# A change to a kernel

A Trainium2 kernel in raw Bass. Each change is traced through the code before it is run; then its result is given, and at the end why.

## The inputs

From the reference program:

~~~python
D_MODEL = 1024
BATCH = 1
SEQ = 2048
DEPTH = 1
HEAD_DIM = 64
ROPE_THETA = 10000.0
RMS_EPS = 1e-6
NEG_INF = -1e30
DIL_PAIRS = ((128, 1), (512, 4), (2048, 16))
DIL_HEADS = 4
DIL_TOTAL_HEADS = len(DIL_PAIRS) * DIL_HEADS
DIL_W = DIL_TOTAL_HEADS * HEAD_DIM
DIL_BLOCK = 64
SWA_Q_HEADS = 8
SWA_KV_HEADS = 2
SWA_WINDOW = 128
SWA_BLOCK = 128
SWA_QW = SWA_Q_HEADS * HEAD_DIM
SWA_KVW = SWA_KV_HEADS * HEAD_DIM
N_BRANCHES = 2
IN_SPLITS = tuple(int(v) for v in np.cumsum([DIL_W, DIL_W, DIL_W, SWA_QW, SWA_KVW, SWA_KVW, D_MODEL]))
IN_WIDTH = 3 * DIL_W + SWA_QW + 2 * SWA_KVW + N_BRANCHES * D_MODEL
MOE_GROUPS = 4
EXPERTS_PER_GROUP = 8
N_EXPERTS = MOE_GROUPS * EXPERTS_PER_GROUP
TOP_K = 2
D_EXPERT = 512
MOE_BLOCK = 128
N_MOD = 6
kernel_name = 'hybrid_dilated_swa_hmoe_adaln_encoder'
_drawn_inputs = setup_inputs
def setup_inputs(seed: int = 0) -> dict:
    key = jax.random.key(seed)
    ks = jax.random.split(key, 20)
    f32 = jnp.float32
    nrm = lambda k, shape, fan: jax.random.normal(k, shape, f32) * (fan ** -0.5)
    L, D = DEPTH, D_MODEL
    return {
        'x': jax.random.normal(ks[0], (BATCH, SEQ, D), f32),
        'c': jax.random.normal(ks[1], (BATCH, D), f32),
        'positions': jnp.broadcast_to(jnp.arange(SEQ, dtype=jnp.int32), (BATCH, SEQ)),
        'w_ada': nrm(ks[2], (L, D, N_MOD * D), D),
        'b_ada': 0.02 * jax.random.normal(ks[3], (L, N_MOD * D), f32),
        'g_mix': 1.0 + 0.05 * jax.random.normal(ks[4], (L, D), f32),
        'w_in': nrm(ks[5], (L, D, IN_WIDTH), D),
        'sink_logits': jax.random.normal(ks[6], (L, SWA_Q_HEADS), f32),
        'w_branch_a': nrm(ks[7], (L, DIL_HEADS * HEAD_DIM, D), DIL_HEADS * HEAD_DIM),
        'w_branch_b': nrm(ks[8], (L, SWA_QW, D), SWA_QW),
        'w_out': nrm(ks[9], (L, D, D), D),
        'g_ffn': 1.0 + 0.05 * jax.random.normal(ks[10], (L, D), f32),
        'w_group': nrm(ks[11], (L, D, MOE_GROUPS), D),
        'b_group': 0.01 * jax.random.normal(ks[12], (L, MOE_GROUPS), f32),
        'w_route': nrm(ks[13], (L, D, N_EXPERTS), D),
        'b_route': 0.01 * jax.random.normal(ks[14], (L, N_EXPERTS), f32),
        'w_expert_gate': nrm(ks[15], (L, N_EXPERTS, D, D_EXPERT), D),
        'w_expert_up': nrm(ks[16], (L, N_EXPERTS, D, D_EXPERT), D),
        'w_expert_down': nrm(ks[17], (L, N_EXPERTS, D_EXPERT, D), D_EXPERT),
        'g_final': 1.0 + 0.05 * jax.random.normal(ks[18], (D,), f32),
    }
def setup_inputs(seed=0):
    import zlib
    import numpy as np
    out = dict(_drawn_inputs(seed))
    spreads = {}
    factors = {'sink_logits': 8.0, 'b_group': 3.189, 'b_route': 3.824}
    for name, (base, spread) in spreads.items():
        noise = np.random.default_rng([zlib.crc32(name.encode()), seed]).standard_normal(out[name].shape)
        drawn = base * np.exp(spread * noise) if base else spread * noise
        out[name] = __import__('jax').numpy.asarray(drawn.astype(out[name].dtype))
    for name, factor in factors.items():
        out[name] = (out[name] * factor).astype(out[name].dtype)
    return out
~~~

## The kernel

This version passes the check below. Parts that the changes do not touch are left out, as marked.

~~~python
import numpy as np
import concourse.bass as bass
from concourse import mybir
from contextlib import ExitStack
F32 = mybir.dt.float32
F32R = mybir.dt.float32r
BF16 = mybir.dt.bfloat16
F16 = mybir.dt.float16
I32 = mybir.dt.int32
ALU = mybir.AluOpType
ACT = mybir.ActivationFunctionType
AX = mybir.AxisListType
ds = bass.ds
P = 128
# ... lines 15 to 18 left out
HD = 64
# ... lines 20 to 28 left out
E = 32
GROUPS = 4
# ... lines 31 to 34 left out
MAX_BLOCKS = SEQ * 2 // BLK + E
# ... lines 36 to 51 left out
XBUF = 3
# ... lines 53 to 58 left out
TILES_PER_GROUP = 2 * TT
PIECE = PASS_COLS // 2
SWA_T0 = 3 * TILES_PER_GROUP
STEPS = 4 * TILES_PER_GROUP
STAT = HD + 2
# ... lines 64 to 68 left out
def wait(eng, sem, n):
    if not (isinstance(n, int) and n <= 0):
        eng.wait_ge(sem, n)
class Chain:
    def __init__(self, eng, sem):
        self.eng, self.sem, self.n = eng, sem, 0
# ... lines 75 to 78 left out
    def join(self):
        wait(self.eng, self.sem, self.n)
# ... lines 81 to 90 left out
def body(nc, A, out, ctx):
# ... lines 92 to 111 left out
    ident = keep("ident", [P, P])
# ... lines 113 to 133 left out
    m2 = Plan(after_hT)
    w_raw = [m2(f"w_raw{c}", [P, PIECE]) for c in range(2)]
    w_hi_at = m2.at
    w_hi = m2("w_hi", [P, 2 * KD, PASS_COLS], F32R)
    first_pass_end = m2.at + KD * PASS_COLS * 4
    w_lo_at = m2.at
    w_lo = m2("w_lo", [P, 2 * KD, PASS_COLS], F32R)
    h_hi = [m2(f"h_hi{c}", [P, KD, P], F32R) for c in range(2)]
    h_lo = [m2(f"h_lo{c}", [P, KD, P], F32R) for c in range(2)]
    kT_dil = m2("kT_dil", [P, SEQ + 2 * HD])
    v_dil = m2("v_dil", [P, TT + 1, P])
    kT_swa_at = m2.at
    kT_swa = m2("kT_swa", [P, SEQ + 2 * P])
    v_swa = m2("v_swa", [P, TT + 2, HD])
    qk_raw = m2("qk_raw", [P, 320])
    qk_tmp = m2("qk_tmp", [P, 320])
    qk_rot = m2("qk_rot", [P, 320])
    qst = [m2(f"qst{c}", [P, 2, P]) for c in range(2)]
    e_sb = [m2(f"e_sb{u}", [P, 2, 384]) for u in range(2)]
    eT = m2("eT", [P, 2, 384])
    o_row = [[m2(f"o_row{c}{u}", [P, 2, STAT]) for u in range(2)] for c in range(2)]
# ... lines 155 to 164 stand in the diff
    late_gain = in_swa("late_gain", [1, CHUNK])
    m0 = Plan(first_pass_end)
    w_first = m0("w_first", [P, KD, PASS_COLS])
    wada = [m0(f"wada{r}", [P, KD // 2, CHUNK]) for r in range(WADA)]
    c_col = m0("c_col", [P, KD])
    bias_gain = m0("bias_gain", [P, 3 * KD])
    bias_col, gain_col = bias_gain[:, 0:2 * KD], bias_gain[:, 2 * KD:3 * KD]
# ... lines 172 to 255 left out
    both = ug("both", E, BF16)
# ... lines 257 to 309 left out
    bank = [ctx.enter_context(nc.psum_tensor(f"bank{i}", [P, 512], F32)) for i in range(3)]
    S_ps = ctx.enter_context(nc.psum_tensor("S_ps", [P, 2, 512], F32))
    E_ps = ctx.enter_context(nc.psum_tensor("E_ps", [P, 2, 512], F32))
    O_ps = ctx.enter_context(nc.psum_tensor("O_ps", [P, 512], F32))
    PS = [bank[0], bank[1], bank[2], S_ps[:, 0, :], S_ps[:, 1, :], E_ps[:, 0, :], E_ps[:, 1, :], O_ps]
    sems = {}
    def sem(name):
        if name not in sems:
            sems[name] = ctx.enter_context(nc.semaphore(name))
        return sems[name]
# ... lines 320 to 323 left out
    KEYS = (256, 256, P, 384)
# ... lines 325 to 338 left out
    def unit(g, T, u):
        return T if g < 3 else 2 * T - SWA_T0 + u
    def units(g):
        return (0,) if g < 3 else (0, 1)
# ... lines 343 to 355 left out
    Y_IN += [(f"o_out{c}1", 16 * (TILES_PER_GROUP // 2 + 1)) for c in range(2)]
    X1_IN = [(f"m_in{c}", 16 * (TT // 2 + 1)) for c in range(2)] + [(f"g_in{c}", 16 * (CHUNKS * KD + 1)) for c in range(2)]
    assert len(Y_IN) == TT
    def group_of(T):
        return min(max(T, 0) // TILES_PER_GROUP, 3)
# ... lines 361 to 367 left out
            return (T - after) // KD
        return None
    HALVES = (slice(0, KD // 2), slice(KD // 2, KD))
    def tile_src(g, T, ks):
        tok = first_token(g, tile_of(T))
        return hT[:, ks, ds(tok, P, step=dilation(g))]
    def schedule(eng, step):
# ... lines 375 to 382 stand in the diff
    MERGE_STEP = {1: 0, 2: 1, 4: 2, 5: 3}
    JOB_STEP = 2
    def job_of(q, tile, rows):
        m = max(m for m, job in enumerate(JOBS) if any(t == tile and r == rows for t, r, _ in job))
        return NJOBS * q + m + 1
    def job_bank(q, m):
        return (2, 3, 6, 7, 2, 3)[m] if q == 0 else 4 * (m % 2) + 2
    @block.sync
    def _(sp):
# ... lines 392 to 394 left out
        def ada_half(n):
            j, h = n // 2, n % 2
            wait(sp, sem("mod_added"), (KD // 2) * (n - WADA + 1))
            sp.dma_start(wada[n % WADA][:], wv[:, h * (KD // 2):(h + 1) * (KD // 2), j * CHUNK:(j + 1) * CHUNK]).then_inc(sem(f"slot_in{n % WADA}"), 16)
        def x_in_round(q):
            wait(sp, sem("xT_done"), KD * (q - XBUF + 1))
            sp.dma_start(x_round[q % XBUF][:], xv[:, ROUND * q:ROUND * (q + 1), :]).then_inc(sem(f"x_in{q % 2}"), 16)
        def late_in(m):
            wait(sp, sem("late_added"), m - 1)
            j, k = FIRST_MOD + m // KD, m % KD
            sp.dma_start(late_w[m % 2][:].rearrange("p (a n) -> p a n", a=1), wv[:, k:k + 1, j * CHUNK:(j + 1) * CHUNK]).then_inc(sem(f"late_in{m % 2}"), 16)
        def late_offsets_in(i):
            wait(sp, sem("late_rows"), i)
# ... lines 408 to 427 left out
        sp.dma_start(sink_bc[:], A["sink_logits"][0:1, :].broadcast_to([P, SWA_HEADS])).then_inc(sem("pos_in"), 16)
# ... lines 429 to 434 left out
        for h in range(2):
            rows = slice(h * (KD // 2), (h + 1) * (KD // 2))
# ... lines 437 to 442 left out
        def step(T, c, gs, loads):
            g = gs[4]
            if late_piece(T) is not None and T + 1 < LATE:
                late_in(T + 1)
            if late_piece(T) is not None and T % KD == KD // 2:
                late_offsets_in(T // KD)
            if late_due(T, 4) is not None:
                late_out(late_due(T, 4))
            if g is not None:
                S = T - 3
                s, t = (S // TT) % 2, tile_of(S)
                tok = first_token(g, t)
                for u in units(g):
                    sp.wait_ge(sem("o_done"), unit(g, S, u) + 1)
                    if g < 3:
                        d = dilation(g)
                        dst = o_dil[g:g + 1, ds(tok, P, step=d), ds(s * (2 * STAT), 2 * STAT)]
                        src = o_row[1 - c][u][:].rearrange("p h m -> p (h m)")
                        dst = dst.rearrange("a p m -> (a p) m")
                    else:
                        dst = o_swa[ds(tok, P), ds(s * 256 + u * 128, 128)].rearrange("p (h m) -> p h m", h=2)
                        src = o_row[1 - c][u][:, :, 0:HD]
                    sp.dma_start(dst, src).then_inc(sem(f"o_out{1 - c}{u}"), 16)
# ... lines 466 to 468 left out
        for c in range(2):
            sp.wait_ge(sem(f"o_out{c}0"), 16 * STEPS // 2)
            sp.wait_ge(sem(f"o_out{c}1"), 16 * TILES_PER_GROUP // 2)
        gv = A["w_gb"]
        def gate_piece(tile, j, last_use):
            wait(sp, sem("g_lo_ready"), last_use)
# ... lines 475 to 506 left out
        for k in range(KD):
            wait(sp, sem("wo_lo_ready"), k - 3)
# ... lines 509 to 513 left out
            if k == 3:
                sp.wait_ge(sem("rows_out"), 16 * LATE_CHUNKS)
                for n, (t, row) in enumerate(((gt1b, 2), (A2b, 4), (B2b, 3))):
                    sp.dma_start(t[:], rows_d[row:row + 1, :].broadcast_to([P, D])).then_inc(sem("rows_in"), 16)
# ... lines 518 to 539 left out
        sp.dma_start(r_bias[:], A["b_rt"][0:1, :].broadcast_to([P, GROUPS + E])).then_inc(sem("rows_in"), 16)
# ... lines 541 to 576 left out
        for t, row in ((gt2b, rows_d[5:6, :]), (gfb, A["g_final"].rearrange("(a n) -> a n", a=1))):
            sp.dma_start(t[:], row.broadcast_to([P, D])).then_inc(sem("rows_in"), 16)
# ... lines 579 to 591 left out
    def _(pool):
# ... lines 593 to 631 left out
        def scale_rows(q):
            pool.wait_ge(sem("rstd"), q + 1)
            for r in POOL_ROWS[q]:
                row = x_round[q % XBUF][:, r, :]
                nc.gpsimd.tensor_scalar(row, row, rstd1[:, ROUND * q + r:ROUND * q + r + 1], None, ALU.mult).then_inc(sem("xn_pool"), 1)
# ... lines 637 to 656 left out
        nc.gpsimd.memset(v_swa[:, TT + 1, :], 0.0).then_inc(sem("attn_consts"), 1)
# ... lines 658 to 696 left out
        total = pool.value_load(ends[0:1, E - 1:E], min_val=E, max_val=MAX_BLOCKS)
# ... lines 698 to 721 left out
        pool.wait_ge(sem("y_out"), 16 * total)
        pool.wait_ge(sem("xg_in"), 16 * (total + 2))
        pool.sem_inc(sem("experts_done"), 1)
        pool.wait_ge(sem("rows_in"), 112)
        for t in range(TT):
            if t not in LAST:
                pool.wait_ge(sem("normed"), t + 1)
                nc.gpsimd.tensor_tensor(yp[t][:, 0, :], yp[t][:, 0, :], gfb[:], ALU.mult).then_inc(sem("out_ready"), 1)
    @block.scalar
    def _(act):
        act.wait_ge(sem("c_in"), 16)
        nc.scalar.activation(c_sil[:], c_col[:], ACT.Silu).then_inc(sem("c_silu"), 1)
        def raise_tile(T, c, g):
            for ks in HALVES:
                nc.scalar.activation(h_hi[c][:, ks], tile_src(g, T, ks), ACT.Copy).then_inc(sem("h_hi_ready"), 1)
        def raise_piece(T, c):
# ... lines 738 to 741 left out
            nc.scalar.activation(w_hi[:, ds(k, 1), c * PIECE:(c + 1) * PIECE], raw, ACT.Copy).then_inc(sem("w_hi_ready"), 1)
        def squares(q):
            act.wait_ge(sem(f"x_in{q % 2}"), 16 * (q // 2 + 1))
            for r in range(ROUND):
                t = ROUND * q + r
                wait(act, sem("sumsq"), t)
                nc.scalar.activation(sq1[:], x_round[q % XBUF][:, r, :], ACT.Square, accum_out=ssq1[:, t:t + 1]).then_inc(sem("sumsq"), 1)
            act.wait_ge(sem("sumsq"), ROUND * (q + 1))
            at = slice(ROUND * q, ROUND * (q + 1))
            nc.scalar.activation(rms1[:, at], ssq1[:, at], ACT.Sqrt, bias=eps_col, scale=1.0 / D).then_inc(sem("rms"), 1)
        def scale_rows(q):
            act.wait_ge(sem("rstd"), q + 1)
            for r in range(ROUND):
                if r not in POOL_ROWS[q]:
                    row = x_round[q % XBUF][:, r, :]
                    nc.scalar.activation(row, row, ACT.Copy, scale=rstd1[:, ROUND * q + r:ROUND * q + r + 1]).then_inc(sem("xn_act"), 1)
# ... lines 758 to 762 left out
        def raise_first(i):
            act.wait_ge(sem(f"w_in{i // 2}"), 16)
            rows = slice(2 * i, 2 * i + 2)
            nc.scalar.activation(w_hi[:, rows, :], w_first[:, rows, :], ACT.Copy).then_inc(sem("w_hi_ready"), 4)
# ... lines 767 to 790 left out
        def take_projection(T, c, g):
            act.wait_ge(sem("proj_done"), T + 1)
            wait(act, sem("rot_done"), T)
            t = tile_of(T)
            src = bank[c]
            nq = 256 if g < 3 else 320
            nc.scalar.activation(qk_raw[:, 0:nq], src[:, 0:nq], ACT.Copy)
            if g == 2:
                last = nc.scalar.activation(v_dil[:, ds(t, 1), :], src[:, 256:384].rearrange("p (a m) -> p a m", a=1), ACT.Copy)
            elif g < 3:
                nc.scalar.activation(v_dil[HD:P, ds(t, 1), :], src[0:HD, 256:384].rearrange("p (a m) -> p a m", a=1), ACT.Copy)
                last = nc.scalar.activation(v_dil[0:HD, ds(t + 1, 1), :], src[HD:P, 256:384].rearrange("p (a m) -> p a m", a=1), ACT.Copy)
# ... lines 803 to 809 stand in the diff
                raise_piece(T, c)
            g2, g3 = gs[3], gs[4]
            def probs_T(u):
                n = unit(g3, T - 3, u)
                act.wait_ge(sem("eT_done"), n + 1)
                w = KEYS[g3]
                src = E_ps[:, 0, 0:2 * w] if g3 < 3 else E_ps[:, :, 0:384]
                if g3 < 3:
                    src = src.rearrange("p (h w) -> p h w", h=2)
                nc.scalar.activation(eT[:, :, 0:w], src, ACT.Copy).then_inc(sem("eT_ready"), 1)
            def exponentials(u):
                n = unit(g2, T - 2, u)
                act.wait_ge(sem("max_ready"), n + 1)
                w = KEYS[g2]
                row = o_row[c][u]
                for h in range(2):
                    last = nc.scalar.activation(e_sb[u][:, h, 0:w], e_sb[u][:, h, 0:w], ACT.Exp, bias=row[:, h, HD:HD + 1],
                                                scale=SCALE, accum_out=row[:, h, HD + 1:HD + 2])
                if g2 == 3:
                    last = nc.scalar.activation(esk[c][u][:], snk[c][u][:], ACT.Exp)
                last.then_inc(sem("exp_done"), 1)
# ... lines 831 to 836 stand in the diff
            if g2 is not None:
                for u in units(g2):
                    exponentials(u)
        schedule(act, step)
        def raise_gate(n, c):
            act.wait_ge(sem("gates_done"), n + 1)
            for j in range(2):
                act.wait_ge(sem(f"g_in{j}"), 16 * (n + 1))
                cols = slice(j * (GATE_COLS // 2), (j + 1) * (GATE_COLS // 2))
                nc.scalar.activation(g_hi[c][:, cols], g_raw[j][:], ACT.Copy).then_inc(sem("g_hi_ready"), 1)
        def raise_chunk(q, k, cc):
            nc.scalar.activation(x_hi[cc][:, ds(k, 1), :], hT[:, ds(k, 1), ds(q * CHUNK, CHUNK)], ACT.Copy).then_inc(sem("x_hi_ready"), 1)
        act.wait_ge(sem("o_done"), SWA_T0 + 2 * TILES_PER_GROUP)
# ... lines 850 to 852 left out
        def job_out(q, m):
# ... lines 854 to 861 left out
            nc.scalar.activation(dst, PS[job_bank(q, m)][:].rearrange("p (k s) -> p k s", k=dst.shape[1]), ACT.Copy).then_inc(sem("oT_ready"), 1)
        def raise_rows(q):
            act.wait_ge(sem("oT_ready"), NJOBS * (q + 1))
            act.wait_ge(sem("gates_done"), KD * q + 2)
            for b in range(3):
                nc.scalar.activation(o_hi[:, 2 * b:2 * b + 2, :], o_in[:, 2 * b:2 * b + 2, :], ACT.Copy).then_inc(sem("o_hi_ready"), 1)
# ... lines 868 to 904 left out
        def high_out(k):
            act.wait_ge(sem(f"slot_in{k % 4}"), 16 * (MOD_LOADS[k % 4] + k // 4 + 1))
            nc.scalar.activation(wo_hi[:, k, :], wo_raw[k % 4][:], ACT.Copy).then_inc(sem("wo_hi_ready"), 1)
        high_out(0)
        def high_tile(t, c, i):
            act.wait_ge(sem(f"m_in{c}"), 16 * (i + 1))
            wait(act, sem("y_done"), t - 1)
            nc.scalar.activation(m_hi[c][:], m_in[c][:], ACT.Copy).then_inc(sem("m_hi_ready"), 1)
# ... lines 913 to 944 left out
        def gate_up_high(e, k, slot, count):
            act.wait_ge(sem(f"ring_in{slot}"), count)
            nc.scalar.activation(gu[:, ds(gu_row(e, 0, k), 1), :], w_in[slot][:].rearrange("p (a n) -> p a n", a=1), ACT.Copy).then_inc(sem("gu_hi_ready"), 1)
        def next_expert_high(g, e, pieces):
            wait(act, sem("gu_done"), g)
            for j in pieces:
                gate_up_high(e + 1, j, j % RING, ring_count(e, j))
        def down_high(g, e, extra=0):
            wait(act, sem("down_done"), g)
            for k in range(KE):
                slot = (KD + k) % RING
                act.wait_ge(sem(f"ring_in{slot}"), ring_count(e, KD + k) - extra)
                nc.scalar.activation(dn_hi[:, k, :], w_in[slot][:], ACT.Copy).then_inc(sem("dn_hi_ready"), 1)
# ... lines 958 to 970 left out
        def block_head(g):
            act.wait_ge(sem("gu_done"), g + 1)
            wait(act, sem("hT_done"), g)
            nc.scalar.activation(hg[:], PS[0][:], ACT.Silu).then_inc(sem("silu_done"), 1)
            rows_T(g + 1)
        def block_tail(g):
# ... lines 977 to 979 left out
            nc.scalar.activation(h_hiT[:], PS[6][:].rearrange("p (k s) -> p k s", k=KE), ACT.Copy).then_inc(sem("hT_high"), 1)
# ... lines 981 to 985 left out
        total = act.value_load(ends[0:1, E - 1:E], min_val=E, max_val=MAX_BLOCKS)
# ... lines 987 to 1011 left out
        def weights_of(t):
            wait(act, sem("mixed"), t - MIXERS + 1)
# ... lines 1014 to 1021 left out
        def norm_rows(t):
            act.wait_ge(sem("rstd"), ROUNDS + TT + t + 1)
            nc.scalar.activation(yp[t][:, 0, :], yp[t][:, 0, :], ACT.Copy, scale=rstd3[:, t:t + 1]).then_inc(sem("normed"), 1)
# ... lines 1025 to 1034 left out
    def _(dve):
        ch = Chain(dve, sem("dve_chain"))
        link = lambda ins: (ch(ins), ch.join())
        def add_chunk(j):
            for k in range(KD):
# ... lines 1040 to 1042 left out
                wait(dve, sem("mod_added"), m)
                acc, w, by = mod_sum[j % 2][:], wada[n % WADA][:, k % (KD // 2), :], c_sil[:, k:k + 1]
                if k == 0:
                    wait(dve, sem("mod_mm"), j - 1)
# ... lines 1047 to 1056 left out
        def row_stats(q):
            dve.wait_ge(sem("rms"), q + 1)
            at = slice(ROUND * q, ROUND * (q + 1))
            nc.vector.reciprocal(rstd1[:, at], rms1[:, at]).then_inc(sem("rstd"), 1)
        def take_blocks(q):
            for k in range(0, KD, 2):
                dve.wait_ge(sem("xT_done"), KD * q + k + 1)
                nc.vector.tensor_scalar(hT[:, k, q * CHUNK:(q + 1) * CHUNK], turn_bank(KD * q + k), A1[:, k:k + 1], B1[:, k:k + 1], ALU.mult, ALU.add).then_inc(sem("h_all"), 1)
# ... lines 1065 to 1073 left out
        pf = pos_f[:].rearrange("p (t a) -> p t a", a=1).broadcast_to([P, 3 * TT, HALF])
        fr = invf[:].rearrange("p (a f) -> p a f", a=1).broadcast_to([P, 3 * TT, HALF])
        link(nc.vector.tensor_tensor(ang[:], pf, fr, ALU.mult))
        link(nc.vector.tensor_scalar(turn[:], ang[:], float(1 / (2 * np.pi)), MAGIC, ALU.mult, ALU.add))
        link(nc.vector.tensor_scalar(turn[:], turn[:], -MAGIC, None, ALU.add))
        for part in PI2:
            link(nc.vector.scalar_tensor_tensor(ang[:], turn[:], -part, ang[:], ALU.mult, ALU.add))
        dve.sem_inc(sem("turned"), 1)
        link(nc.vector.tensor_scalar(nsink[:], sink_bc[:], -1.0, None, ALU.mult))
# ... lines 1083 to 1097 left out
        def rotary(S, g):
            row = tile_of(S) + (0 if g == 3 else TT * g)
            nh = 4 if g < 3 else 5
            dve.wait_ge(sem("proj_evicted"), S + 1)
            wait(dve, sem("qkT_done"), S)
            cos_b = cos_t[:, ds(row, 1), :].broadcast_to([P, 2 * nh, HALF])
            sin_b = sin_t[:, ds(row, 1), :].broadcast_to([P, nh, HALF])
# ... lines 1105 to 1107 left out
            nc.vector.tensor_tensor(qk_rot[:, 0:nh * HD].rearrange("p (h m) -> p h m", m=HALF), raw.rearrange("p (h m) -> p h m", m=HALF), cos_b, ALU.mult)
            nc.vector.scalar_tensor_tensor(tmp4[:, :, 0:HALF], r4[:, :, HALF:HD], -1.0, sin_b, ALU.mult, ALU.mult)
            nc.vector.tensor_tensor(tmp4[:, :, HALF:HD], r4[:, :, 0:HALF], sin_b, ALU.mult).then_inc(sem("rot_parts"), 1)
            dve.wait_ge(sem("rot_parts"), S + 1)
            nc.vector.tensor_tensor(qk_rot[:, 0:nh * HD], qk_rot[:, 0:nh * HD], qk_tmp[:, 0:nh * HD], ALU.add).then_inc(sem("rot_done"), 1)
        def late_add(m):
            i, k = m // KD, m % KD
            dve.wait_ge(sem(f"late_in{m % 2}"), 16 * (m // 2 + 1))
            wait(dve, sem("late_added"), m)
            acc, w, by = late_sum[i % 2][:], late_w[m % 2][:], c_sil[:, k:k + 1]
            if k == 0:
                wait(dve, sem("late_mm"), i - 1)
                ins = nc.vector.tensor_scalar(acc, w, by, None, ALU.mult)
            else:
                ins = nc.vector.scalar_tensor_tensor(acc, w, by, acc, ALU.mult, ALU.add)
            ins.then_inc(sem("late_added"), 1)
        def late_take(i):
            j = FIRST_MOD + i
            dve.wait_ge(sem("late_mm"), i + 1)
            dve.wait_ge(sem("g_in"), 32 + 16 * (i + 1) + 16 * min(max(j - 7, 0), 2))
            wait(dve, sem("rows_out"), 16 * i)
            ins = nc.vector.tensor_tensor(late_row[:], PS[6][0:1, :], late_bias[:], ALU.add)
            if j // 2 == 4:
# ... lines 1131 to 1138 stand in the diff
                    rotary(S, g1)
                dve.wait_ge(sem("qkT_done"), S + 1)
                t = tile_of(S)
                q = qst[1 - c]
                tb = bank[2]
                for pair in range(1 if g1 < 3 else 2):
                    nc.vector.tensor_copy(q[:, pair, :], tb[:, pair * P:(pair + 1) * P])
# ... lines 1146 to 1151 left out
            if late_piece(T) is not None:
                late_add(T)
            if late_due(T, 3) is not None:
                late_take(late_due(T, 3))
            for u in (0, 1):
                if g2 is not None and u in units(g2):
                    S = T - 2
                    n = unit(g2, S, u)
                    dve.wait_ge(sem("s_done"), n + 1)
                    w = KEYS[g2]
                    e = e_sb[u][:, :, 0:w]
                    src, mk = S_ps[:, :, 0:w], mask_dil if g2 < 3 else mask_swa
                    keys = slice(HD, HD + w) if g2 == 2 else slice(0, w)
                    m = mk[:, ds(mask_index(g2, tile_of(S)), 1), keys].broadcast_to([P, 2, w])
                    nc.vector.tensor_tensor(e, src, m, ALU.add).then_inc(sem("masked"), 1)
                    if g2 == 3 and u == 1 and gs[1] is not None:
                        rotary(T, 3)
                    dve.wait_ge(sem("masked"), n + 1)
                    wait(dve, sem("max_ready"), n)
                    nc.vector.tensor_reduce(mx[:], e, AX.X, ALU.max).then_inc(sem("maxed"), 1)
                    dve.wait_ge(sem("maxed"), n + 1)
                    wait(dve, sem(f"o_out{c}{u}"), 8 * (S - c) if u == 0 else 8 * (S - c) - 8 * SWA_T0)
                    negm = o_row[c][u][:, :, HD:HD + 1].rearrange("p h a -> p (h a)")
                    if g2 < 3:
                        nc.vector.tensor_scalar(negm, mx[:], -SCALE, None, ALU.mult).then_inc(sem("max_ready"), 1)
                    else:
                        head = ((S // TT) % 2) * 4 + 2 * u
# ... lines 1179 to 1200 stand in the diff
        def lower_chunk(q, k, cc):
            dve.wait_ge(sem("x_hi_ready"), KD * q + k + 1)
            at = (slice(None), ds(k, 1), ds(q * CHUNK, CHUNK))
            nc.vector.tensor_tensor(hT_lo[at], hT[at], x_hi[cc][:, ds(k, 1), :].bitcast(F32), ALU.subtract).then_inc(sem("x_lo_ready"), 1)
        def merge_link(ins, n):
            ins.then_inc(sem("merge_step"), 1)
            dve.wait_ge(sem("merge_step"), n)
        def merge_tile(j):
# ... lines 1209 to 1211 left out
            den = rows[:, :, :, HD + 1:HD + 2].rearrange("p g h a -> p g (h a)")
            w = wg[j % 2]
            per_h = lambda t2: t2[:].rearrange("p (a h) -> p a h", a=1).broadcast_to([P, 3, DIL_HEADS])
# ... lines 1215 to 1219 left out
            merge_link(nc.vector.tensor_tensor(wden[:], w[:], den, ALU.mult), n + 3)
            merge_link(nc.vector.tensor_reduce(dsum[:], wden[:].rearrange("p g h -> p h g"), AX.X, ALU.add), n + 4)
            merge_link(nc.vector.reciprocal(dsum[:], dsum[:]), n + 5)
            merge_link(nc.vector.tensor_tensor(w[:], w[:], per_h(dsum), ALU.mult), n + 6)
            flat_w = w[:].rearrange("p g (h a) -> p (g h) a", a=1).broadcast_to([P, 3 * DIL_HEADS, HD])
            vals = rows.rearrange("p g h m -> p (g h) m")[:, :, 0:HD]
            merge_link(nc.vector.tensor_tensor(vals, vals, flat_w, ALU.mult), n + 7)
            part = lambda g: rows[:, g, :, 0:HD]
            merge_link(nc.vector.tensor_tensor(part(0), part(0), part(1), ALU.add), n + 8)
            nc.vector.tensor_tensor(oa[j % 2].rearrange("p (h m) -> p h m", m=HD), part(0), part(2), ALU.add).then_inc(sem("oa_ready"), 1)
        def lower_rows(q):
            for b in range(3):
                dve.wait_ge(sem("o_hi_ready"), 3 * q + b + 1)
                at = (slice(None), slice(2 * b, 2 * b + 2), slice(None))
# ... lines 1234 to 1240 left out
        for q in range(CHUNKS):
            more = q + 1 < CHUNKS
            for n in range(KD):
# ... lines 1244 to 1250 left out
                nc.vector.tensor_tensor(sig[:, 0, :], sig[:, 0, :], PS[4 * c + 2][:], ALU.mult)
                nc.vector.tensor_tensor(sig[:, 1, :], sig[:, 1, :], PS[4 * c + 3][:], ALU.mult).then_inc(sem("gated"), 1)
                dve.wait_ge(sem("gated"), N + 3)
                nc.vector.tensor_tensor(mg[c][:], sig[:, 0, :], sig[:, 1, :], ALU.add).then_inc(sem("merged"), 1)
# ... lines 1255 to 1260 left out
        def residual(t, c, i):
            dve.wait_ge(sem("y_done"), t + 1)
            wait(dve, sem(f"x1_out{c}"), 32 * i)
            for j in range(2):
                last = nc.vector.tensor_tensor(x1[c][:, j * 512:(j + 1) * 512], PS[2 * c + j][:], gt1b[:, j * 512:(j + 1) * 512], ALU.mult)
# ... lines 1266 to 1268 left out
            nc.vector.tensor_tensor(x1[c][:], x1[c][:], x_in[c][:], ALU.add).then_inc(sem("x1_ready"), 1)
            dve.wait_ge(sem("sumsq"), 1 * TT + t + 1)
            nc.vector.tensor_scalar(st2[:, 1:2], st2[:, 0:1], 1.0 / D, EPS, ALU.mult, ALU.add).then_inc(sem("meansq"), 1)
            dve.wait_ge(sem("rms"), ROUNDS + t + 1)
            nc.vector.reciprocal(st2[:, 3:4], st2[:, 2:3]).then_inc(sem("rstd"), 1)
            dve.wait_ge(sem("rstd"), ROUNDS + t + 1)
            nc.vector.scalar_tensor_tensor(h2[c][:], x1[c][:], st2[:, 3:4], A2b[:], ALU.mult, ALU.mult).then_inc(sem("h2_scaled"), 1)
            dve.wait_ge(sem("h2_scaled"), t + 1)
            nc.vector.tensor_tensor(h2[c][:], h2[c][:], B2b[:], ALU.add).then_inc(sem("h2_ready"), 1)
# ... lines 1278 to 1291 left out
        rb = r_bias[:].rearrange("p (a n) -> p a n", a=1).broadcast_to([P, TT, GROUPS + E])
# ... lines 1293 to 1313 left out
        nc.vector.tensor_tensor(both[:], oh[0][:], oh[1][:], ALU.add).then_inc(sem("both_ready"), 1)
# ... lines 1315 to 1351 left out
        for k in range(2):
# ... lines 1353 to 1355 left out
            nc.vector.tensor_tensor(lane_oh[k][:], wide_rows(iota_r, P), lane_f[:, :, k:k + 1].broadcast_to([P, TT, P]), ALU.is_equal).then_inc(sem("oh_ready"), 1)
# ... lines 1357 to 1381 left out
        def block_head(g):
            dve.wait_ge(sem("silu_done"), g + 1)
            nc.vector.tensor_tensor(hg[:], hg[:], PS[1][:], ALU.mult).then_inc(sem("h_ready"), 1)
# ... lines 1385 to 1391 left out
        total = dve.value_load(ends[0:1, E - 1:E], min_val=E, max_val=MAX_BLOCKS)
# ... lines 1393 to 1413 left out
        def add_residual(t):
            dve.wait_ge(sem("mixed"), t + 1)
            row = yp[t][:, 0, :]
            for j in range(2):
                half = slice(j * 512, (j + 1) * 512)
                last = nc.vector.tensor_tensor(yp[t][:, 0, half], PS[2 * (t % MIXERS) + j][:], gt2b[:, half], ALU.mult)
# ... lines 1420 to 1422 left out
            nc.vector.tensor_tensor(row, row, xl[:, t, :], ALU.add).then_inc(sem("acc_ready"), 1)
        def finish(t):
            dve.wait_ge(sem("rms"), ROUNDS + TT + t + 1)
            nc.vector.reciprocal(rstd3[:, t:t + 1], rms3[:, t:t + 1]).then_inc(sem("rstd"), 1)
            if t in LAST:
                dve.wait_ge(sem("normed"), t + 1)
                nc.vector.tensor_tensor(yp[t][:, 0, :], yp[t][:, 0, :], gfb[:], ALU.mult).then_inc(sem("last_ready"), 1)
# ... lines 1430 to 1436 left out
    def _(pe):
# ... lines 1438 to 1444 left out
        def turn_blocks(q, ks):
            pe.wait_ge(sem("xn_pool"), sum(len(rows) for rows in POOL_ROWS[:q + 1]))
            pe.wait_ge(sem("xn_act"), sum(ROUND - len(rows) for rows in POOL_ROWS[:q + 1]))
            for k in ks:
# ... lines 1449 to 1451 left out
                for r in range(ROUND):
                    last = nc.tensor.transpose(turn_bank(n)[:, r * P:(r + 1) * P], x_round[q % XBUF][:, r, k * P:(k + 1) * P], ident[:])
                last.then_inc(sem("xT_done"), 1)
        pe.wait_ge(sem("g_in"), 32)
        nc.tensor.transpose(bank[2][:, 2 * TT:2 * TT + 3 * KD], vec_rows[:], ident[0:3 * KD, 0:3 * KD])
        pe.wait_ge(sem("pos_cast"), 2)
        nc.tensor.transpose(bank[2][:, 0:TT], pos_rows[:], ident[0:TT, 0:TT])
        by_r = pos_4[:].rearrange("b (i r) -> b r i", r=4)
        for r in range(4):
            last = nc.tensor.transpose(bank[2][:, TT + 4 * r:TT + 4 * r + 4], by_r[:, r, :], ident[0:4, 0:4])
# ... lines 1462 to 1468 left out
            turn_blocks(q, range(KD))
        pe.wait_ge(sem("h_all"), TT)
        pe.wait_ge(sem("h_all_act"), TT)
        def project(T, c, g, ks):
            row = ((T // TT) % 2) * KD
            for k in ks:
                for a, (x, w) in enumerate(((h_hi, w_hi), (h_hi, w_lo), (h_lo, w_hi))):
# ... lines 1476 to 1481 stand in the diff
                pe.wait_ge(sem("h_lo_ready"), 2 * T + 1)
                pe.wait_ge(sem("w_lo_ready"), TT * (T // TT) + TT)
                wait(pe, sem("proj_evicted"), T - 1)
                project(T, c, g, (0, 1, 2, 3))
            if late_due(T, 2) is not None:
                i = late_due(T, 2)
# ... lines 1488 to 1493 stand in the diff
                if g1 < 3:
                    nc.tensor.transpose(tb[:, 0:P], qk_rot[:, 0:P], ident[:])
                    last = nc.tensor.transpose(tb[:, P:2 * P], qk_rot[:, P:2 * P], ident[:])
                else:
                    nc.tensor.transpose(tb[:, 0:P], qk_rot[:, 0:P], ident[:])
                    nc.tensor.transpose(tb[:, P:2 * P], qk_rot[:, P:2 * P], ident[:])
                    last = nc.tensor.transpose(tb[0:HD, 2 * P:3 * P], qk_rot[:, 2 * P:2 * P + HD], ident[:])
                last.then_inc(sem("qkT_done"), 1)
            if g is not None:
                pe.wait_ge(sem("h_lo_ready"), 2 * T + 2)
                project(T, c, g, (4, 5))
            two = (g2 == 3 or g3 == 3)
            for u in (0, 1):
                if g3 is not None and u in units(g3):
                    n = unit(g3, T - 3, u)
                    pe.wait_ge(sem("exp_done"), n + 1)
                    for h in range(2):
                        nj = KEYS[g3] // P
                        for j in range(nj):
# ... lines 1513 to 1518 stand in the diff
                    if isinstance(T, int) and T - 1 >= STEPS:
                        pe.wait_ge(sem("qk_ready"), STEPS)
# ... lines 1521 to 1526 stand in the diff
                        if g2 < 3:
                            last = nc.tensor.matmul(S_ps[:, h, 0:w], qst[c][at, 0, :], kT_dil[at, ds(t * P + (HD if g2 == 2 else 0), w)], start=True, stop=True)
                        else:
                            last = nc.tensor.matmul(S_ps[:, h, 0:w], qst[c][at, u, :], kT_swa[at, ds(t * P, w)], start=True, stop=True)
                    last.then_inc(sem("s_done"), 1)
                if g is not None:
                    if u == 0:
                        project(T, c, g, (6,) if two else (6, 7))
                    elif two:
                        project(T, c, g, (7,))
                if g3 is not None and u in units(g3):
# ... lines 1538 to 1551 stand in the diff
        parts = lambda w, x: ((w[0], x[0]), (w[0], x[1]), (w[1], x[0]))
        def job(q, m):
            for i, (tile, rows, k) in enumerate(JOBS[m]):
                j = TILES * q + tile
                if rows == "a":
                    pe.wait_ge(sem("oa_ready"), j + 1)
                else:
                    pe.wait_ge(sem(f"od_in{j % 2}"), 32 * (j // 2 + 1))
                src = oa[j % 2] if rows == "a" else ob[j % 2]
                last = nc.tensor.transpose(PS[job_bank(q, m)][:, i * P:(i + 1) * P], src[:, k * P:(k + 1) * P], ident[:])
# ... lines 1562 to 1616 left out
        def turn_tile(t, c):
            pe.wait_ge(sem("h2_ready"), t + 1)
            wait(pe, sem("h2T_ready"), t)
            for k in range(KD):
                last = nc.tensor.transpose(PS[4 + k // 4][:, (k % 4) * P:(k % 4 + 1) * P], h2[c][:, k * P:(k + 1) * P], ident[:])
            last.then_inc(sem("h2T_done"), 1)
        def route_tile(t):
            pe.wait_ge(sem("h2T_ready"), t + 1)
            wait(pe, sem("logits_ready"), t)
# ... lines 1626 to 1661 left out
        total = pe.value_load(ends[0:1, E - 1:E], min_val=E, max_val=MAX_BLOCKS)
        def turn_rows(g):
            pe.wait_ge(sem("xg_in"), 16 * (g + 1))
            wait(pe, sem("xT_ready"), g)
# ... lines 1666 to 1668 left out
        def gate_up(g, e):
            pe.wait_ge(sem("xT_ready"), g + 1)
            wait(pe, sem("h_ready"), g)
# ... lines 1672 to 1712 left out
        for t in range(TT):
            pe.wait_ge(sem("mixers"), t + 1)
            pe.wait_ge(sem(Y_IN[t][0]), Y_IN[t][1])
            wait(pe, sem("gated_rows"), t - MIXERS + 1)
# ... lines 1717 to 1753 left out
~~~

## The check

Each version is built for the chip and then run in the instruction-level simulator with its race detector on. The run must end, and the outputs must be finite and agree with the reference within bounds. A version can fail by a data race, a semaphore race, a deadlock, NaN or inf, wrong values, a read of memory that it has not written, or a refusal by the build. The simulator fills memory that was never written with NaN and refuses most reads of bytes that still belong to an earlier tile. The race detector takes semaphore waits and drains, with what follows from them, as order. Queue order serves between TensorE's matmuls and transposes, except in the row-tile case below; on another engine it does not order a compute instruction's write after an earlier compute instruction's read, whatever the distance. It also counts as data races, when nothing orders them, two engines on one PSUM bank and 32-partition quadrant, reads included; two matmuls from different row tiles of one tiling mode into one bank and quadrant; and two Pool instructions in which different Q7 cores both read or both write the same 16 partitions, the cores being counted from each operand's start partition. A wait on an engine's compute instruction covers its earlier compute instructions. Most reads of SBUF or PSUM bytes last written under another tensor's name are refused, padding included.

## Change 1, to the kernel above

~~~diff
--- before.py
+++ after.py
@@ -155,10 +155,11 @@
     mx = m2("mx", [P, 2])
     snk = [[m2(f"snk{c}{u}", [P, 2]) for u in range(2)] for c in range(2)]
     esk = [[m2(f"esk{c}{u}", [P, 2]) for u in range(2)] for c in range(2)]
-    rden = m2("rden", [P, 2])
+    rden = [m2(f"rden{u}", [P, 2]) for u in range(2)]
     late_w = [m2(f"late_w{c}", [P, CHUNK]) for c in range(2)]
     late_sum = [m2(f"late_sum{c}", [P, CHUNK]) for c in range(2)]
     late_row = m2("late_row", [1, CHUNK])
+    o_turn = m2("o_turn", [P, P])
     assert m2.at <= top_start, (m2.at, top_start)
     in_swa = Plan(kT_swa_at + P * 4)
     late_bias = in_swa("late_bias", [1, CHUNK])
@@ -375,8 +376,11 @@
         def straight(T):
             gs = [group_of(x) if 0 <= x < STEPS else None for x in (T + 1, T, T - 1, T - 2, T - 3)]
             step(T, T % 2, gs, T < STEPS - TT)
-        for T in range(STEPS + 3):
+        for T in range(STEPS + 4):
             straight(T)
+    O_COLS = slice(384, 512)
+    def second_pair(T):
+        return unit(3, T - 4, 1) if 3 * TILES_PER_GROUP <= T - 4 < STEPS else None
     JOBS = ([(0, "b", k) for k in range(4)], [(u, "a", k) for k in range(2) for u in range(2)], [(1, "b", k) for k in range(4)],
             [(2, "b", k) for k in range(4)], [(u, "a", k) for k in range(2) for u in (2, 3)], [(3, "b", k) for k in range(4)])
     assert len(JOBS) == NJOBS
@@ -803,7 +807,13 @@
             else:
                 last = nc.scalar.activation(v_swa[:, ds(t + 1, 1), :], src[:, 320:384].rearrange("p (a m) -> p a m", a=1), ACT.Copy)
             last.then_inc(sem("proj_evicted"), 1)
+        def take_turned(n):
+            act.wait_ge(sem("pv_done"), n + 1)
+            wait(act, sem("o_turned"), n - SWA_T0)
+            nc.scalar.activation(o_turn[:], O_ps[:, 0:P], ACT.Copy).then_inc(sem("o_taken"), 1)
         def step(T, c, gs, loads):
+            if second_pair(T) is not None:
+                take_turned(second_pair(T))
             if gs[0] is not None:
                 raise_tile(T + 1, 1 - c, gs[0])
             if loads and not (isinstance(T, int) and T + TT >= PASSES * TT):
@@ -831,6 +841,7 @@
             if g3 is not None:
                 probs_T(0)
             if g3 == 3:
+                take_turned(unit(3, T - 3, 0))
                 probs_T(1)
             if gs[1] is not None:
                 take_projection(T, c, gs[1])
@@ -1131,8 +1142,21 @@
                 link(ins)
                 ins = nc.vector.scalar_tensor_tensor(late_row[:], late_row[:], 1.0, late_gain[:], ALU.add, ALU.mult)
             ins.then_inc(sem("late_rows"), 1)
+        def share(n, u, row, esk_u):
+            total = rden[u]
+            den = row[:, :, HD + 1:HD + 2].rearrange("p h a -> p (h a)")
+            nc.vector.tensor_tensor(total[:], den, esk_u[:], ALU.add).then_inc(sem("den_step"), 1)
+            dve.wait_ge(sem("den_step"), 2 * (n - SWA_T0) + 1)
+            nc.vector.reciprocal(total[:], total[:]).then_inc(sem("den_step"), 1)
+            dve.wait_ge(sem("den_step"), 2 * (n - SWA_T0) + 2)
+            rb = total[:].rearrange("p (h a) -> p h a", a=1).broadcast_to([P, 2, HD])
+            dve.wait_ge(sem("o_turned"), n - SWA_T0 + 1)
+            src = S_ps[:, 0, O_COLS].rearrange("p (h m) -> p h m", h=2)
+            nc.vector.tensor_tensor(row[:, :, 0:HD], src, rb, ALU.mult).then_inc(sem("o_done"), 1)
         def step(T, c, gs, loads):
             g1, g2, g3 = gs[2], gs[3], gs[4]
+            if second_pair(T) is not None:
+                share(second_pair(T), 1, o_row[c][1], esk[c][1])
             if g1 is not None:
                 S = T - 1
                 if g1 < 3:
@@ -1179,22 +1203,13 @@
                         nc.vector.scalar_tensor_tensor(negm, mx[:], -SCALE, nsink[:, ds(head, 2)], ALU.mult, ALU.min).then_inc(sem("nm_step"), 1)
                         dve.wait_ge(sem("nm_step"), n - SWA_T0 + 1)
                         nc.vector.tensor_tensor(snk[c][u][:], negm, sink_bc[:, ds(head, 2)], ALU.add).then_inc(sem("max_ready"), 1)
-                if g3 is not None and u in units(g3):
-                    S = T - 3
-                    n = unit(g3, S, u)
-                    row = o_row[1 - c][u]
+                if g3 is not None and g3 < 3 and u == 0:
+                    n = unit(g3, T - 3, u)
                     dve.wait_ge(sem("pv_done"), n + 1)
                     src = O_ps[:, 0:P].rearrange("p (h m) -> p h m", h=2)
-                    if g3 < 3:
-                        nc.vector.tensor_copy(row[:, :, 0:HD], src).then_inc(sem("o_done"), 1)
-                    else:
-                        den = row[:, :, HD + 1:HD + 2].rearrange("p h a -> p (h a)")
-                        nc.vector.tensor_tensor(rden[:], den, esk[1 - c][u][:], ALU.add).then_inc(sem("den_step"), 1)
-                        dve.wait_ge(sem("den_step"), 2 * (n - SWA_T0) + 1)
-                        nc.vector.reciprocal(rden[:], rden[:]).then_inc(sem("den_step"), 1)
-                        dve.wait_ge(sem("den_step"), 2 * (n - SWA_T0) + 2)
-                        rb = rden[:].rearrange("p (h a) -> p h a", a=1).broadcast_to([P, 2, HD])
-                        nc.vector.tensor_tensor(row[:, :, 0:HD], src, rb, ALU.mult).then_inc(sem("o_done"), 1)
+                    nc.vector.tensor_copy(o_row[1 - c][u][:, :, 0:HD], src).then_inc(sem("o_done"), 1)
+                if g3 == 3 and u == 1:
+                    share(unit(3, T - 3, 0), 0, o_row[1 - c][0], esk[1 - c][0])
             if gs[1] == 3 and g2 != 3:
                 rotary(T, 3)
         schedule(dve, step)
@@ -1476,6 +1491,11 @@
                     last = nc.tensor.matmul(bank[c][:, 0:PASS_COLS].rearrange("p (a m) -> p a m", a=1), x[c][:, k, :], w[:, ds(row + k, 1), :], start=(k == 0 and a == 0), stop=(k == KD - 1 and a == 2))
             if ks[-1] == KD - 1:
                 last.then_inc(sem("proj_done"), 1)
+        def turn_output(n, scores):
+            pe.wait_ge(sem("o_taken"), n - SWA_T0 + 1)
+            pe.wait_ge(sem("masked"), scores)
+            pe.wait_ge(sem("o_done"), n)
+            nc.tensor.transpose(S_ps[:, 0, O_COLS], o_turn[:], ident[:]).then_inc(sem("o_turned"), 1)
         def step(T, c, gs, loads):
             g, g1, g2, g3 = gs[1], gs[2], gs[3], gs[4]
             if g is not None:
@@ -1488,6 +1508,8 @@
                 pe.wait_ge(sem("late_added"), KD * (i + 1))
                 wait(pe, sem("late_rows"), i)
                 nc.tensor.matmul(PS[6][0:1, :], ones_col, late_sum[i % 2][:], start=True, stop=True).then_inc(sem("late_mm"), 1)
+            if second_pair(T) is not None:
+                turn_output(second_pair(T), unit(3, min(T - 3, STEPS - 1), 1) + 1)
             if g1 is not None:
                 pe.wait_ge(sem("rot_done"), T)
                 tb = bank[2]
@@ -1513,6 +1535,8 @@
                             dst = E_ps[:, 0, (nj * h + j) * P:(nj * h + j + 1) * P] if g3 < 3 else E_ps[:, h, j * P:(j + 1) * P]
                             last = nc.tensor.transpose(dst, e_sb[u][:, h, j * P:(j + 1) * P], ident[:])
                     last.then_inc(sem("eT_done"), 1)
+                if g3 == 3 and u == 1:
+                    turn_output(unit(3, T - 3, 0), unit(3, min(T - 2, STEPS - 1), int(g2 is None)) + 1)
                 if g2 is not None and u in units(g2):
                     S = T - 2
                     n = unit(g2, S, u)
@@ -1521,6 +1545,8 @@
                     else:
                         pe.wait_ge(sem("qk_ready"), T)
                     wait(pe, sem("masked"), n)
+                    if u == 0 and second_pair(T) is not None:
+                        pe.wait_ge(sem("o_done"), second_pair(T) + 1)
                     t, w = tile_of(S), KEYS[g2]
                     for h in range(2):
                         at = slice(h * HD, (h + 1) * HD)
@@ -1538,14 +1564,23 @@
                     S = T - 3
                     n = unit(g3, S, u)
                     pe.wait_ge(sem("eT_ready"), n + 1)
-                    wait(pe, sem("o_done"), n)
                     t = tile_of(S)
                     nj = KEYS[g3] // P
-                    for h in range(2):
+                    if g3 < 3:
+                        wait(pe, sem("o_done"), n)
+                        for h in range(2):
+                            for j in range(nj):
+                                v = v_dil[:, ds(t + j, 1), h * HD:(h + 1) * HD]
+                                last = nc.tensor.matmul(O_ps[:, h * HD:(h + 1) * HD].rearrange("p (a m) -> p a m", a=1), eT[:, h, j * P:(j + 1) * P], v,
+                                                        start=(j == 0), stop=(j == nj - 1))
+                    else:
+                        if n == SWA_T0:
+                            pe.wait_ge(sem("o_done"), n)
+                        wait(pe, sem("o_taken"), n - SWA_T0)
                         for j in range(nj):
-                            v = v_dil[:, ds(t + j, 1), h * HD:(h + 1) * HD] if g3 < 3 else v_swa[:, ds(t + j, 1), :]
-                            last = nc.tensor.matmul(O_ps[:, h * HD:(h + 1) * HD].rearrange("p (a m) -> p a m", a=1), eT[:, h, j * P:(j + 1) * P], v,
-                                                    start=(j == 0), stop=(j == nj - 1))
+                            for h in range(2):
+                                last = nc.tensor.matmul(O_ps[h * HD:(h + 1) * HD, 0:P], v_swa[:, t + j, :], eT[:, h, j * P:(j + 1) * P],
+                                                        start=(j == 0), stop=(j == nj - 1))
                     last.then_inc(sem("pv_done"), 1)
         schedule(pe, step)
         pe.sem_inc(sem("gates_done"), 2)
~~~

### Trace

1. Hunks in order.
- Allocation: `rden` becomes two tiles; new SBUF tile `o_turn` [P, P].
- `schedule` runs `STEPS + 4` steps; `O_COLS` = 384:512; `second_pair(T)` gives unit (T-4, u=1) of group 3.
- ACT: `take_turned` copies `O_ps` to `o_turn`; waits `pv_done`, `o_turned`; increments `o_taken`. Called at step start (u=1 of T-4) and between `probs_T(0)` and `probs_T(1)`.
- DVE: `share` reads `S_ps[:, 0, O_COLS]`, writes `o_row`, uses `den_step`, `o_turned`, `o_done`. The old group 3 block is removed.
- PE: `turn_output` transposes `o_turn` into `S_ps[:, 0, O_COLS]`; a new `o_done` wait before scores; group 3 PV matmuls swap operands and write `O_ps[h*HD:(h+1)*HD, 0:P]`.

2. Numbers. SEQ 2048 / P gives TT = 16, `TILES_PER_GROUP` 32, `SWA_T0` 96, `STEPS` 128. Group 3 unit n = 2S - 96 + u; let m = n - 96. Step T handles `second_pair` m = 2T-199 (T = 100..131), PV of m = 2T-198 and 2T-197 (T = 99..130), scores of n = 2T-100+u (T = 98..129). Step 131 has `gs` all None, so only the second pair m = 63 runs.

3. New matmuls: legal, and do the two groups clear each other? `v_swa[:, t+j, :]` is [128, 64] stationary, `eT[:, h, ...]` is [128, 128] moving, output 64 partitions from 0 or 64, 128 columns. Both use all 128 rows, so no row tiles differ. The Trainium skill, PSUM — Partial Sum Buffer, states that a `first_mm` clears bits only on the quadrants written, and that groups in different quadrants of one bank are independent. h=0 has quadrants 0-1, h=1 has 2-3, so the interleaved `start=(j == 0)` is sound. The result is [(h,d), query]; the transpose gives [query, (h,d)], matching `"p (h m) -> p h m"`.

4. `O_ps` handover. ACT reads after `pv_done >= n+1`. The next PV waits `o_taken >= n - SWA_T0`: m=1 needs 1, given by take of m=0. For m=0, `o_done >= 96` covers the DVE copy of unit 95. Closed on both sides.

5. `o_turn`. Written by ACT for m after `o_turned >= m`, read by PE after `o_taken >= m+1`. First write precedes first read under its own name.

6. Bank of `S_ps[:, 0, :]`: can PE write while DVE reads? Columns 0:384 hold scores and 384:512 the turned output, one bank, so every pair needs order.
- Transpose of m=0, T=99: waits `masked >= unit(3,97,0)+1 = 99`, the read of scores 98 just written; `o_done >= 96`. DVE `share` waits `o_turned >= 1`.
- PE then goes straight, in the same u=1 trip, to scores n = 99. Its waits: `qk_ready`, `masked >= 99`. The new `o_done` wait applies only to `u == 0`.
- DVE at u=1: waits `s_done >= 100`, masks scores 99, then `share(m=0)` reads the bank. So that read comes after the scores 99 matmuls through `s_done`. No conflict there.
- Next PE write, T=100: `turn_output(97, unit(3,97,1)+1 = 100)` waits `masked >= 100` and `o_done >= 97`, the share of n=96. Ordered.
- DVE `share(97)` at start of T=100 waits `o_turned >= 2`; scores n=100 wait `o_done >= 98`. Ordered.
- Last trips: T=130, `g2` None, `turn_output(158, unit(3,127,1)+1 = 160)`, `o_done >= 158`; T=131, `turn_output(159, 160)`, `o_done >= 159`. `masked` totals 96+64 = 160, reachable.
- Score matmuls with `start=True` clear bits, not data, so the turned columns survive.

7. Removed wait: `wait(pe, sem("o_done"), n)` no longer precedes group 3 PV. What else did it cover? `e_sb` and `o_row` reuse are tested next.
- `e_sb[u]`: DVE's masked write of S+1 must follow the PE transposes of S. It waits `s_done`, whose matmuls follow those transposes in PE's queue. Unchanged.
- `E_ps`: transposes of u=1 follow PV u=0, which waits `eT_ready`. Unchanged.
- `eT`: `probs_T` waits `eT_done`, whose transposes follow the prior PV on PE. Holds.

8. `share` reads `den` and `esk` before its `o_turned` wait; the removed block had `pv_done` in front. Is the read ordered after `exp_done` of n?
- `share(n, 0)` at T: n's exponentials ran in ACT step T-1. DVE has waited `s_done` for scores u=1 at T, issued after PE waited `exp_done` for unit (T-3, 1). Covered.
- At T=130 `g2` is None, so no `s_done` wait. n = 158, S = 127; exponentials at the end of ACT step 129. DVE in step 130: `share(157)` waits `o_turned >= 62`. That transpose stands early in PE step 130, before `exp_done >= 159` is waited, and needs `o_taken >= 62`. ACT's `take_turned(157)` is the first thing of ACT step 130, after step 129's `exponentials` for 158 and 159 in queue. The check states that a wait on an engine's compute instruction covers its earlier compute instructions, so both are covered.
- `share(n, 1)` at T: unit (T-4, 1), exponentials in ACT step T-2; DVE's step T-1 waits cover them as above.

9. Buffers of the delayed share. S = T-4 has parity c, so `o_row[c][1]` and `esk[c][1]` are right. Their next writers are for S+2 = T-2 in step T. DVE's `negm` write waits `o_out{c}1 >= 8*(S-c) - 768`, i.e. the store of unit (T-4, 1). SP issues it in its step T-1 after `o_done >= n+1`, which share gives at the start of DVE step T, before that wait. No cycle in the printed SP lines. ACT's `esk` and `den` rewrite follows `max_ready`, after that share.

10. `rden[u]`: rewrite at m+2 against the multiply of m. Between them DVE waits `den_step` on later instructions of its own, which covers the multiply. `den_step` counts 2 per share in order m = 0, 1, 2, matching `2m+1`, `2m+2`.

11. Deadlock, step T=100. PE: project needs `h_lo_ready`; its producer lies in omitted lines. ACT take(97) needs `pv_done >= 98` (PE step 99) and `o_turned >= 1`. PE turn(97) needs the share of 96 from DVE step 99, which needs PE and ACT work of step 99. DVE share(97) needs turn(97). PE's project ahead of it waits `h_lo_ready >= 201` and `proj_evicted >= 99`; tile T is raised in step T-1 (`raise_tile(T + 1, ...)`), the lowering is not printed. `h_lo_ready >= 202` likewise. Mid-step: ACT take(98) needs PV u=0 and `o_turned >= 2`; PE turn(98) needs it and `masked >= 101`, DVE u=0, which needs scores 100. `probs_T(1)` follows. PV u=1 needs `o_taken >= 3`. No cycle.

12. After the loop. ACT waits `o_done >= 160`, reached at T=131. PE passes `gates_done` and may reuse `PS[3]`; `job_bank` 3 and the gate banks are guarded by omitted lines. SP waits all `o_out` before `gate_piece`. Space grows by about 0.5 KiB per partition; the total cannot be formed.

13. No fault follows from the printed lines. The riskiest access is the transpose into `S_ps[:, 0, O_COLS]` and its DVE read, closed by the `masked` and `o_done` waits in `turn_output` and `pe.wait_ge(sem("o_done"), second_pair(T) + 1)`. Residual risk lies in space and the omitted tail. The version should pass.

Verdict before the run: it passes the check (chance of passing: 72 in 100).

### Result

The version passed the check. It also gave the right result on a Trainium2 chip.

## Why change 1 passed

A near version failed with a data race:

~~~text
PsumBankConflict: PSUM bank conflict (core 0): DVE READ(S_ps) and the earlier PE WRITE(S_ps) both use PSUM bank 3, partitions 0-31, and nothing orders them: the earlier instruction is PE instruction #5261 and engine DVE is only synchronized with PE instructions through #5254.
Prior Instruction I-17756 :  PE Matmult wait:S[masked]>=158 out=[dt.float32@S_ps_set:[[1024, 128], [1, 384]]] in=[dt.float32@sb_kT_swa_74_set+1920:[[2304, 64], [1, 384]], dt.float32@sb_qst1_80_set:[[256, 64], [1, 128]]] start_tensor_calc=True stop_tensor_calc=True tile_size=(64, 128) tile_position=(0, 0) 
[cut]
~~~

From that version to this one:

~~~diff
--- before.py
+++ after.py
@@ -1546,4 +1546,6 @@
                         pe.wait_ge(sem("qk_ready"), T)
                     wait(pe, sem("masked"), n)
+                    if u == 0 and second_pair(T) is not None:
+                        pe.wait_ge(sem("o_done"), second_pair(T) + 1)
                     t, w = tile_of(S), KEYS[g2]
                     for h in range(2):
~~~

The change puts two tenants in one PSUM bank: the scores in `S_ps[:, 0, 0:384]` and the turned output in `S_ps[:, 0, O_COLS]`. The deciding rule stands in the check, and in the Trainium skill, PSUM — Partial Sum Buffer: two engines on one bank and quadrant collide even on disjoint columns, so ordering goes by bank, not by address.

The weakest place is the start of a step. DVE's `share(second_pair(T), ...)` reads the bank after waiting only on `o_turned`. PE's next write there is the u=0 score matmul, whose `wait(pe, sem("masked"), n)` covers the mask read of unit n-1 from the step before, not that share. Its other wait, on `qk_ready`, asks for `STEPS` at T = 129, a count that step T = 128 already waited for, so it adds no order there. The line `pe.wait_ge(sem("o_done"), second_pair(T) + 1)` holds the matmul until the share's multiply completes.

The near version lacks it. Its message names the matmul: `wait:S[masked]>=158`, 384 columns of `S_ps`, `sb_qst1`. That is n = 158 = 2·127 − 96, step T = 129, c = 1; offset 1920 is t·128 with t = 15. The DVE instruction is cut off. It is likely the share of `second_pair(129)` = 155, synchronized with PE only through #5254, likely the transpose that raises `o_turned`; the line there waits `o_done >= 156`. Message and skill page agree. The chip run of this version was right; no chip run of the near version is given.

The trace in hindsight. Step 6 decided it: it treated columns 0:384 and 384:512 as one bank and closed the share-versus-scores pair with `o_done >= 98` at T=100, the very wait the near version lacks. The result settles the open doubts: the space growth and the reuse of `PS[3]` after the loop in step 12, and the absence of a deadlock in step 11. Step 11 (the producer of `h_lo_ready`) and step 12 (space total, bank guards after the loop) rested on left-out lines; step 2 inferred TT = 16, which offset 1920 in the near version's message supports.

To carry over. When a change places a new result in spare columns of a PSUM bank that another engine already uses, list every access to that bank in step order and find a semaphore wait between each DVE read and the next PE write. Disjoint columns give no protection, and an existing wait may cover only the old reader.
